# A change to a kernel

A Trainium2 kernel in raw Bass. Each change is traced through the code before it is run; then its result is given, and at the end why.

## The inputs

From the reference program:

~~~python
D_MODEL = 1024
BATCH = 1
SEQ = 1024
DEPTH = 1
MIX_WIDTH = D_MODEL
RWKV_WIDTH = MIX_WIDTH // 2
RWKV_HEAD_DIM = 64
RWKV_HEADS = RWKV_WIDTH // RWKV_HEAD_DIM
RWKV_DECAY_LORA = 64
RWKV_AAA_LORA = 64
RWKV_GATE_LORA = 128
RWKV_GN_EPS = 64e-5
GLA_WIDTH = MIX_WIDTH - RWKV_WIDTH
GLA_HEADS = 4
GLA_DV = GLA_WIDTH // GLA_HEADS
GLA_DK = GLA_DV // 2
GLA_KEY_WIDTH = GLA_HEADS * GLA_DK
GLA_GATE_LORA = 16
GLA_GATE_TEMP = 16.0
GLA_CHUNK = 64
CONV_WIDTH = 3
PLE_DIM = 256
D_FF = -(-8 * D_MODEL // (3 * 256)) * 256
NORM_EPS = 1e-6
RWKV_SPLITS = (RWKV_WIDTH, 2 * RWKV_WIDTH, 3 * RWKV_WIDTH,
               3 * RWKV_WIDTH + 2 * RWKV_DECAY_LORA,
               3 * RWKV_WIDTH + 2 * RWKV_DECAY_LORA + RWKV_AAA_LORA)
RWKV_IN_WIDTH = RWKV_SPLITS[-1] + RWKV_GATE_LORA
GLA_SPLITS = (2 * GLA_KEY_WIDTH + GLA_WIDTH, 2 * GLA_KEY_WIDTH + 2 * GLA_WIDTH)
GLA_IN_WIDTH = GLA_SPLITS[-1] + 2 * GLA_GATE_LORA
IN_WIDTH = RWKV_IN_WIDTH + GLA_IN_WIDTH
GRID_W = 64
def setup_inputs(seed=0):
    out = dict(first_inputs(seed))
    for name, value in second_inputs(seed + 1).items():
        if name != "x":
            out[name + "_2"] = value
    return out
def setup_inputs(seed=0):
    import zlib
    import numpy as np
    out = dict(_drawn_inputs(seed))
    spreads = {}
    factors = {'rwkv_ln_b': 5.857,
     'gla_a_up': 3.0,
     'ple_gate_b': 8.0,
     'ctx_2': 6.264,
     'c_ctx_2': 3.003,
     'b_ada_2': 3.407,
     'norm1_g_2': 8.0,
     'norm2_g_2': 22.074,
     'dw_bias_2': 36.919,
     'conv_ln_g_2': 51.803,
     'conv_ln_b_2': 47.371,
     'rpb_2': 25.1,
     'final_g_2': 21.769}
    for name, (base, spread) in spreads.items():
        noise = np.random.default_rng([zlib.crc32(name.encode()), seed]).standard_normal(out[name].shape)
        drawn = base * np.exp(spread * noise) if base else spread * noise
        out[name] = __import__('jax').numpy.asarray(drawn.astype(out[name].dtype))
    for name, factor in factors.items():
        out[name] = (out[name] * factor).astype(out[name].dtype)
    return out
~~~

## The kernel

This version passes the check below. Parts that the changes do not touch are left out, as marked.

~~~python
import math
from contextlib import ExitStack
import numpy as np
import concourse.bass as bass
from concourse import mybir
F32 = mybir.dt.float32
F32R = mybir.dt.float32r
ALU = mybir.AluOpType
ACTF = mybir.ActivationFunctionType
AX = mybir.AxisListType
PART = 128
TOK = 1024
HALF = 512
D = 1024
DC = D // PART
CH = 64
NBLK = TOK // PART
RW = 512
# ... lines 19 to 23 left out
GLEV = LEVELS
# ... lines 25 to 27 left out
CTX = 256
HEADS = 8
GRID = 64
ROWS = TOK // GRID
WIN_R, WIN_C = 8, 16
RPB_R, RPB_C = 2 * WIN_R - 1, 2 * WIN_C - 1
TAPS = 31
# ... lines 35 to 37 left out
def constants():
# ... lines 39 to 53 left out
        ps, pq = pos[:, None], pos[None, :]
# ... lines 55 to 86 left out
    inv = (np.float32(10000.0) ** (-np.arange(n, dtype=f) / n)).astype(f)
# ... lines 88 to 103 left out
    def one(self, *name):
        self.n += 1
        if name:
            self.at[name] = self.n
        return self.sem, self.step
# ... lines 109 to 121 left out
    def wait_ge(self, *marks):
        for counter, n in marks:
            if counter.real and n > self.seen.get(counter, 0):
                self.seen[counter] = n
                self.e.wait_ge(counter.sem, n * counter.step)
# ... lines 127 to 130 left out
def two(x):
    return x.rearrange("p (h t) -> p h t", h=2)
def half(h):
    return slice(h * HALF, (h + 1) * HALF)
def blk(n):
    return slice(n * PART, (n + 1) * PART)
# ... lines 137 to 154 left out
class Kernel:
    def __init__(self, nc, ins, out):
# ... lines 157 to 162 left out
        self.sp = self.engine("sp", nc.sync)
        self.engines = (self.pe, self.act, self.dve, self.pool, self.sp)
        self.t_misc, self.t_h, self.t_st, self.t_in = (self.transfer(n) for n in ("t_misc", "t_h", "t_st", "t_in"))
# ... lines 166 to 174 left out
        self.ps = nc.alloc_psum_tensor("ps", [PART, 8, HALF], F32)
        self.room, self.made, self.also = 0, 0, {}
        self.dram = {}
        for n, shape in (("h", (NBLK, PART, D)), ("rows", (4, D)), ("la", (NBLK, PART, 512)), ("sg", (2, NBLK + 1, PART, RW)), ("lo", (3, PART, TOK)),
                         ("nd", (2, LANES, PART, CH)), ("zd", (2, 8, 4, 2, 2, 16, 16)), ("v", (PART, 4, TOK)), ("y_gla", (PART, 4, TOK)),
                         ("rpb", (HEADS, RPB_R, GRID, PART))):
            self.dram[n] = nc.dram_tensor(f"{n}_dram", shape, F32, kind="Internal").ap()
# ... lines 182 to 198 left out
    def meet(self, me, name, *more):
        me.at["end", name] = me.n
        if more:
            self.also[name] = more
        me.wait_ge(*(other["end", name] for other in self.engines), *self.also.get(name, ()))
    def col(self, name, k=0, rows=PART):
        at = self.cols_at[name] + k
        return self.cols[0:rows, at:at + 1]
    def bank2(self, j, m=PART, w=HALF):
        return self.ps[0:m, 2 * (j % 2):2 * (j % 2) + 2, 0:w]
# ... lines 209 to 242 left out
        self.base = -(-self.nc.sbuf_base // 32) * 32
        self.cols = sb("cols", [PART, self.nt * PART])
        self.ident, self.ones = sb("ident", [PART, PART]), sb("ones", [PART, PART])
# ... lines 246 to 342 left out
    def put(self, kb, name, shape, dt=F32):
        self.room = self.r0 + int(1024 * kb)
        return self.sb(name, shape, dt)
    def plan_tail(self):
        put, wide, rows = self.put, [PART, DC, TOK], [PART, NBLK, D]
# ... lines 348 to 358 left out
        self.e, self.n3_w, self.g5 = put(136, "e", rows), put(168, "n3_w", row), put(168, "g5", row)
        self.gw, self.gw_h = put(32, "gw", [PART, DC, D]), put(172, "gw_h", [PART, DC, D], F32R)
        self.gw_l, self.pj_l = put(32, "gw_l", [PART, DC, D], F32R), put(104, "pj_l", [PART, 2, D], F32R)
        self.hT = [(put(96 + 8 * k, "hT_h", [PART, DC, PART], F32R), put(100 + 8 * k, "hT_l", [PART, DC, PART], F32R)) for k in range(2)]
        self.b_row, self.ple_w = put(112, "b_row", row), put(116, "ple_w", row)
        self.hx = put(0, "hx_h", wide, F32R), [put(120, "hx_l0", hf, F32R), put(136, "hx_l1", hf, F32R)]
        self.Yc, self.VVe, self.q, self.qr = put(32, "Yc", [PART, 4, TOK]), put(48, "VVe", [PART, NBLK, RW]), put(64, "q", [PART, 4, TOK]), put(80, "qr", [PART, 4, TOK])
        self.hc = [put(80, "hc_h", [PART, DC, CTX], F32R), put(88, "hc_l", [PART, DC, CTX], F32R)]
        self.cw = [[put(at + 4 * k, "cw", row, dt) for k in range(2)] for at, dt in ((96, F32), (112, F32R), (104, F32R))]
        self.kr, self.cp = put(152, "kr", [PART, 4, TOK]), put(168, "cp", [PART, 4, TOK + TAPS - 1])
# ... lines 369 to 375 stand in the diff
        self.Qb, self.Qc, self.ob = put(144, "Qb", [PART, 8, PART]), put(148, "Qc", [PART, 8, PART]), put(28, "ob", [PART, 8, PART])
        self.sc, self.P, self.PT = ([put(at + 3 * k, n, [PART, 768]) for k in range(2)] for n, at in (("sc", 0), ("P", 6), ("PT", 184)))
        self.o2_w, self.o2_h, self.y2_h, self.H2 = put(112, "o2_w", [PART, DC, D]), put(0, "o2_h", [PART, DC, D], F32R), put(64, "y2_h", wide, F32R), put(152, "H2", rows)
        self.o2_l, self.Ya_l, self.Yc_l = put(112, "o2_l", [PART, DC, D], F32R), put(96, "Ya_l", [PART, 4, TOK], F32R), put(32, "Yc_l", [PART, 4, TOK], F32R)
        self.g1_row, self.hs_b, self.g7 = put(144, "g1_row", row), put(148, "hs_b", row), put(200, "g7", row)
        self.hx2 = [(put(48, "hx2_h0", hf, F32R), put(184, "hx2_l0", hf, F32R)), (put(0, "hx2_h1", hf, F32R), put(16, "hx2_l1", hf, F32R))]
        self.hs4_b = [put(96 + 4 * t, "hs4_b", row) for t in range(4)]
        self.f2 = self.mlp_tiles(1, uw=112, ul=112, uh=120, dw=128, dl=128, dh=136, hh=64, hl=72)
        self.relu, self.relu2, self.g2_row, self.fg = put(80, "relu", [PART, TOK]), put(84, "relu2", [PART, TOK]), put(32, "g2_row", row), put(36, "fg", row)
# ... lines 385 to 456 left out
    def pool_program(self):
# ... lines 458 to 461 left out
        self.gla_scan_pool()
        self.meet(self.pool, "gla_out")
        for q in range(32, 96):
            self.ada_pool(q)
        self.meet(self.pool, "rwkv_in")
        self.meet(self.pool, "rwkv_prep")
# ... lines 468 to 474 stand in the diff
    def split_load_sp(self, tag, ring, blocks, j, low=None):
        sp, w = self.sp, blocks[j]
        if j >= 2:
            sp.wait_ge((low or self.dve)[tag, "wl", j - 2])
        kc, m = w.shape[0] // PART, w.shape[1]
        sp.e.dma_start(ring[0][j % 2][:, 0:kc * m].rearrange("p (c n) -> p c n", c=kc), w.rearrange("(c p) n -> p c n", p=PART)) \
            .then_inc(*self.t_w[j % 2].one(tag, "w", j))
# ... lines 482 to 487 left out
    def split_low(self, eng, tag, ring, blocks, j):
        n = blocks[j].shape[0] // PART * blocks[j].shape[1]
        eng.wait_ge(self.act[tag, "wh", j])
        if j >= 2:
            eng.wait_ge(self.pe[tag, j - 2])
        eng.e.tensor_tensor(ring[2][j % 2][:, 0:n], ring[0][j % 2][:, 0:n], ring[1][j % 2][:, 0:n].bitcast(F32), ALU.subtract) \
            .then_inc(*eng.one(tag, "wl", j))
    def split_low_dve(self, tag, ring, blocks, j):
        self.split_low(self.dve, tag, ring, blocks, j)
    def split_pe(self, tag, ring, blocks, x, evac, order, ready={}, after={}, low=None):
        pe, ps, begun = self.pe, self.ps, set()
        for j, h in order:
# ... lines 500 to 506 stand in the diff
            for k in range(kc):
                xh, xl = x(k, h)
                pe.e.matmul(ps[0:m, 2 * (j % 2) + h, :], wh[:, k, :], xh, start=(k == 0), stop=False)
                pe.e.matmul(ps[0:m, 2 * (j % 2) + h, :], wh[:, k, :], xl, start=False, stop=False)
                mm = pe.e.matmul(ps[0:m, 2 * (j % 2) + h, :], wl[:, k, :], xh, start=False, stop=(k == kc - 1))
            if j in begun:
                mm.then_inc(*pe.one(tag, j))
            begun.add(j)
            if (j, h) in after:
# ... lines 516 to 524 left out
    def rsqrt_dve(self, tag, n, sums, op0, c0, op1=None, c1=None, src=None, dst=None):
        dve = self.dve
        v, y, t = (self.st[:, k, 0:n] for k in range(3))
        dve.wait_ge(*sums)
        dve.c.tensor_scalar(v, self.ps[:, 4, 0:n] if src is None else src, c0, c1, op0, op1 if op1 is not None else ALU.bypass).then_inc(*dve.one(tag, "v"))
        dve.wait_ge(self.act[tag, "sqrt"])
        dve.c.reciprocal(y, y).then_inc(*dve.one())
        dve.c.tensor_tensor(t, y, y, ALU.mult).then_inc(*dve.one())
        dve.c.tensor_tensor(t, t, v, ALU.mult).then_inc(*dve.one())
        dve.c.tensor_scalar(t, t, -0.5, 1.5, ALU.mult, ALU.add).then_inc(*dve.one())
        dve.c.tensor_tensor(y if dst is None else dst, y, t, ALU.mult).then_inc(*dve.one(tag, "y"))
# ... lines 536 to 539 left out
    def over_dve(self, tag, cols, tmp):
        dve = self.dve
        nb, heads = cols.shape[1], cols.shape[2]
        wide = tmp[:, 0:nb * PART].rearrange("p (b h w) -> p b h w", b=nb, h=heads)
        dve.c.tensor_copy(wide, cols.unsqueeze(3).to_broadcast([PART, nb, heads, PART // heads])).then_inc(*dve.one(tag, "wide"))
    def over_pe(self, tag, nb, tmp):
        pe = self.pe
        pe.wait_ge(self.dve[tag, "wide"])
        for t in range(nb):
            tr = pe.e.transpose(self.ps[:, 6 + t // 4, (t % 4) * PART:(t % 4 + 1) * PART], tmp[:, blk(t)], self.ident[:])
        tr.then_inc(*pe.one(tag, "over"))
    def token_sums_pe(self, src, sel, col, nb, *name):
        pe = self.pe
        for t in range(nb):
            mm = pe.e.matmul(self.ps[:, 4, col + 2 * t:col + 2 * t + 2], src[:, blk(t)], sel, start=True, stop=True)
        mm.then_inc(*pe.one(*name))
    def setup_sp(self):
        sp = self.sp
        sp.e.dma_start(self.ident[:], self.i["k_ident"]).then_inc(*self.t_misc.one("ident"))
        sp.wait_ge(self.dve["zeroed"])
        for at, k, src in self.columns.rows:
            sp.e.dma_start(self.rows[at % PART:at % PART + k, at // PART, 0:src.shape[1]], src).then_inc(*self.t_misc.one("rows"))
        self.meet(sp, "setup")
    def setup_pe(self):
        pe = self.pe
        pe.wait_ge(self.t_misc["rows"])
        for t in range(self.nt):
            tr = pe.e.transpose(self.ps[:, 0, blk(t)], self.rows[:, t, :], self.ident[:])
        tr.then_inc(*pe.one("cols"))
        self.meet(pe, "setup")
    def setup_dve(self):
        dve = self.dve
        dve.e.memset(self.ones[:], 1.0).then_inc(*dve.one())
# ... lines 573 to 580 left out
    def load_x_pe(self):
        pe = self.pe
        for t in range(NBLK):
# ... lines 584 to 586 left out
            for c in range(DC):
                tr = pe.e.transpose(self.ps[:, 2 * (t % 2) + c // 4, (c % 4) * PART:(c % 4 + 1) * PART], self.x_row[t % 3][:, blk(c)], self.ident[:])
            tr.then_inc(*pe.one("x_t", t))
# ... lines 590 to 599 left out
    def load_x_dve(self):
        dve, at = self.dve, self.cols_at["norm_mix_pre"]
        def low(t):
            dve.wait_ge(self.act["x_h", t])
            self.part_dve(self.xs[1][:, :, blk(t)], self.x_w[t % 2][:], self.xs[0][:, :, blk(t)], "x_l", t)
# ... lines 605 to 616 left out
    def gla_in_sp(self):
        sp, i, blocks = self.sp, self.i, self.gla_blocks()
# ... lines 619 to 625 left out
        for d in range(2):
            sp.e.dma_start(self.g_aup[16 * d:16 * d + 16, 256 * d:256 * d + 256], i["gla_a_up"][0, d]).then_inc(*self.t_misc.one())
            sp.e.dma_start(self.g_ab[:, 256 * d:256 * d + 256], i["gla_a_b"][0, d:d + 1, :].to_broadcast([PART, 256])) \
                .then_inc(*self.t_misc.one("g_ab"))
# ... lines 630 to 640 left out
        sp.e.dma_start(self.dram["la"].rearrange("n p c -> p n c"), self.g_la[:]).then_inc(*self.t_misc.one("la"))
        self.meet(sp, "gla_in", self.t_misc["la"], self.t_h["rpb"])
    def gla_in_pe(self):
        pe, blocks = self.pe, self.gla_blocks()
        def decays(t):
            pe.wait_ge(self.dve["alo"], self.t_misc["g_ab"], self.act["x_inv"])
# ... lines 647 to 650 left out
        after = {(j, 1): (lambda t=j - 2: decays(t)) for j in range(2, 6)}
        after[0, 1] = lambda: self.over_pe("x", NBLK, self.x_w[0][:].rearrange("p a b -> p (a b)"))
# ... lines 653 to 658 left out
    def gla_in_act(self):
        act, at, blocks = self.act, self.cols_at, self.gla_blocks()
        act.e.activation(self.cc[:, :, 0], self.cols[:, at["c_2"]:at["c_2"] + DC], ACTF.Silu).then_inc(*act.one())
        act.e.activation(self.cc[:, :, 1], self.cols[:, at["c_ctx"]:at["c_ctx"] + DC], ACTF.Silu).then_inc(*act.one("cc"))
# ... lines 663 to 668 left out
        act.wait_ge(self.pe["x", "over"])
        act.e.activation(two(self.g_inv[:]), self.ps[:, 6:8, :], ACTF.Copy).then_inc(*act.one("x_inv"))
        act.wait_ge(act["cc"])
        hs = (slice(0, NBLK // 2), slice(NBLK // 2, NBLK))
        for j in range(13):
# ... lines 674 to 676 left out
            if 2 <= j < 10:
                act.wait_ge(self.dve["g_cv", j - 1])
                act.e.activation(self.g_qkv[:, j - 2, :], self.g_cv[(j - 1) % 2][:], ACTF.Silu).then_inc(*act.one("g_s", j - 1))
# ... lines 680 to 696 left out
        dve, blocks = self.dve, self.gla_blocks()
# ... lines 698 to 723 left out
                dve.c.tensor_scalar(o[:], z[:, 0:TOK], self.col("conv", n), None, ALU.mult).then_inc(*dve.one())
                dve.c.scalar_tensor_tensor(out=o[:], in0=z[:, 1:TOK + 1], scalar=self.col("conv", n + 8), in1=o[:], op0=ALU.mult, op1=ALU.add) \
                    .then_inc(*dve.one())
                dve.c.scalar_tensor_tensor(out=o[:], in0=z[:, 2:TOK + 2], scalar=self.col("conv", n + 16), in1=o[:], op0=ALU.mult, op1=ALU.add) \
# ... lines 728 to 746 left out
        sp, i, la = self.sp, self.i, self.dram["la"]
# ... lines 748 to 782 left out
        pe, act, dve, ps = self.pe, self.act, self.dve, self.ps
# ... lines 784 to 822 left out
        pe, ps, Kb, Qs = self.pe, self.ps, self.g_Kb[n % 2], self.g_Qs[n % 2]
# ... lines 824 to 846 left out
    def gla_scan_act(self):
        pe, act, dve, ps = self.pe, self.act, self.dve, self.ps
# ... lines 849 to 866 left out
        for u in range(-2, NSUB):
            n, g = u + 1, u + 2
            if 0 <= u < NSUB - 1:
                act.wait_ge(dve["g_S", u - 1])
                for l in range(4):
                    last = (CH - 1, 0)[l // 2]
                    act.e.activation(self.g_S[(u + 1) % 2][:, l, :], self.g_S[u % 2][:, l, :], ACTF.Copy,
                                     scale=self.g_E[u % 2][:, l, GLEV + 1, last:last + 1]).then_inc(*act.one("g_dec", u))
# ... lines 875 to 893 left out
    def gla_scan_dve(self):
        pe, act, dve, ps = self.pe, self.act, self.dve, self.ps
# ... lines 896 to 901 left out
        def scores(n, d):
            SM, P = self.g_SM[d], self.g_P[n % 2][:, L[d]]
# ... lines 904 to 978 left out
        sp, blocks = self.sp, self.rwkv_blocks()
# ... lines 980 to 992 left out
    def rwkv_in_pe(self):
        blocks = self.rwkv_blocks()
        after = {(j, 1): (lambda g=g: self.ada_sum_pe(g)) for g, j in zip(range(4, 11), (3, 5, 6, 8, 10, 11, 13))}
        after[0, 1] = lambda: self.over_pe("xr", NBLK, self.r_sh[1][:])
# ... lines 997 to 1000 left out
        act, blocks = self.act, self.rwkv_blocks()
# ... lines 1002 to 1017 left out
    def rwkv_in_dve(self):
        dve, blocks = self.dve, self.rwkv_blocks()
# ... lines 1020 to 1024 left out
        for j in range(15):
            dst, mu, rows = self.rwkv_dst(j)
# ... lines 1027 to 1042 left out
        sp, i, sg = self.sp, self.i, self.dram["sg"]
# ... lines 1044 to 1047 left out
        for dst, src in ((self.r_wlo2[:], self.dram["lo"][0]), (self.r_alo2[:], self.dram["lo"][1, 0:CH]), (self.r_hsel[:], i["k_head_sel"]),
                         (self.r_aup[:], i["rwkv_a_up"][0])):
# ... lines 1050 to 1061 left out
    def rwkv_prep_pe(self):
        pe, ps = self.pe, self.ps
        for r, src in enumerate((self.gain[:, 0, :], self.mod[:, 16:24, 0], self.gain[:, 2, :], self.mod[:, 40:48, 0])):
            tr = pe.e.transpose(ps[0:DC, 5, blk(r)], src, self.ident[:])
# ... lines 1066 to 1130 left out
        sp, i, sg, pe, dve = self.sp, self.i, self.dram["sg"], self.pe, self.dve
# ... lines 1132 to 1180 left out
    def rwkv_scan_pe(self):
        pe, act, dve, ps = self.pe, self.act, self.dve, self.ps
        self.meet(pe, "rwkv_const", self.t_misc["r_const"])
        for b in range(NSUB):
            for x in range(4):
                for H in H01:
                    tr = pe.e.matmul(ps[H, b // 2, (b % 2) * 256 + x * CH:(b % 2) * 256 + (x + 1) * CH], self.rkv[H, 8 + x, b * CH:(b + 1) * CH],
# ... lines 1188 to 1191 left out
        for u in range(-2, NSUB):
# ... lines 1193 to 1218 left out
            if n < NSUB:
                for d in range(2):
                    pe.wait_ge(dve["nm", n, d])
                    for x in range(4):
                        for w in range(2):
                            for H in H01:
                                tr = pe.e.matmul(ps[H, 4 * d, x * PART + w * CH:x * PART + (w + 1) * CH], self.BK[H, 4 * d + x, w, :], self.eye[H, :],
# ... lines 1226 to 1273 left out
        pe, act, dve, ps = self.pe, self.act, self.dve, self.ps
# ... lines 1275 to 1311 left out
    def substitute_dve(self, n):
# ... lines 1313 to 1317 left out
        N, Z = self.N16[:, 0], self.Z16[:, 0, 1]
        def both(x, second, first, rest):
            return bass.AP(tensor=x.tensor, offset=x.offset + first, ap=[x.ap[0], [second - first, 2]] + rest)
        for s in range(15):
# ... lines 1322 to 1326 left out
            col = both(N, nn + (q + 1) * 16 + q, p, [[16, k], [0, s + 1]])
# ... lines 1328 to 1331 left out
        pe, act, dve, ps = self.pe, self.act, self.dve, self.ps
# ... lines 1333 to 1401 left out
        sp, i = self.sp, self.i
        for dst, src in ((self.r_hones[:], i["k_head_ones"]), (self.r_hsel2[:], i["k_head_sel"]), (self.r_gup[:], i["rwkv_g_up"][0]),
                         (self.r_sglo2[:], self.dram["lo"][2])):
# ... lines 1405 to 1423 left out
    def rwkv_out_pe(self):
        pe, dve, act = self.pe, self.dve, self.act
        pe.wait_ge(self.t_misc["ro"])
        for c in range(5):
# ... lines 1428 to 1435 left out
            if c:
# ... lines 1437 to 1442 left out
                for t in range(NBLK):
                    tr = pe.e.transpose(self.ps[:, 6 + t // 4, (t % 4) * PART:(t % 4 + 1) * PART], self.r_wide[(c - 1) % 2][:, blk(t)], self.ident[:])
# ... lines 1445 to 1484 left out
        pe, act, dve, ps = self.pe, self.act, self.dve, self.ps
# ... lines 1486 to 1520 left out
        act.e.activation(junk, x, ACTF.Square, accum_out=self.st[:, 0, c]).then_inc(*act.one(tag, "sq", t))
# ... lines 1522 to 1535 left out
    def turn_pe(self, src, bank, *name):
        pe = self.pe
        for c in range(DC):
            tr = pe.e.transpose(self.ps[:, bank + c // 4, (c % 4) * PART:(c % 4 + 1) * PART], src[:, blk(c)], self.ident[:])
# ... lines 1540 to 1559 left out
        sp, i = self.sp, self.i
# ... lines 1561 to 1628 left out
        sp, pe = self.sp, self.pe
# ... lines 1630 to 1653 left out
    def mlp_pe(self, tag, f, nblk, nb, x, read, turn, ready, between=lambda: None):
        pe, act, dve, ps = self.pe, self.act, self.dve, self.ps
        def ups(g, order):
# ... lines 1657 to 1659 left out
            for b, h in order:
# ... lines 1661 to 1666 left out
                for k in range(DC):
                    col = slice(b * D + k * PART, b * D + (k + 1) * PART)
# ... lines 1669 to 1750 left out
    def mlp_dve(self, tag, f, nblk, finish, hidden, add, early, tail=lambda t: None):
# ... lines 1752 to 1810 left out
        sp, i, pe = self.sp, self.i, self.pe
# ... lines 1812 to 1828 left out
    def p_turn_pe(self):
        pe = self.pe
        pe.wait_ge(self.t_in["p"], self.dve["f", "hid", self.LAST])
        for k in range(2):
            for t in range(NBLK):
                tr = pe.e.transpose(self.ps[:, 2 * k + t // 4, (t % 4) * PART:(t % 4 + 1) * PART], self.p_row[:, t, blk(k)], self.ident[:])
            tr.then_inc(*pe.one("p_t", k))
    def ple_pe(self):
# ... lines 1837 to 1844 left out
        for t in range(NBLK):
            if t + 1 < NBLK:
                self.h2_turn_pe(t + 1)
            pe.wait_ge(dve["hT", t], act["n4", "sq", t - 2] if t >= 2 else act["e", NBLK - 2 + t])
# ... lines 1849 to 1857 left out
    def hx_turn_pe(self, t):
        self.pe.wait_ge(self.dve["n5", "hs", t])
        if t:
            self.pe.wait_ge(self.dve["hx", t - 1])
        self.turn_pe(self.e[:, t, :], 6, "n5", "tr", t)
    def h2_high_act(self, t):
        self.act.wait_ge(self.pe["n3", "tr", t])
# ... lines 1865 to 1873 left out
    def hx_low_dve(self, t):
        self.dve.wait_ge(self.act["hx", t])
        self.part_dve(self.hx[1][t // 4][:, :, blk(t % 4)], self.turned(6), self.hx[0][:, :, blk(t)], "hx", t)
    def ple_act(self):
        act, pe, dve = self.act, self.pe, self.dve
        act.wait_ge(self.t_misc["pj"], dve["f", "hl", self.LAST])
# ... lines 1880 to 1890 left out
        for t in range(NBLK):
            act.wait_ge(pe["pp", t])
            act.e.activation(two(self.e[:, t, :]), self.bank2(t), ACTF.Copy).then_inc(*act.one("e", t))
        self.h2_high_act(0)
        self.h2_high_act(1)
        for t in range(NBLK + 1):
# ... lines 1897 to 1899 left out
            if t < NBLK:
                act.wait_ge(dve["gb", t])
                act.e.activation(self.bank2(t), self.bank2(t), ACTF.Sigmoid).then_inc(*act.one("sig", t))
# ... lines 1903 to 1926 left out
    def ple_dve(self):
# ... lines 1928 to 1947 left out
        for t in range(NBLK + 1):
# ... lines 1949 to 1953 left out
            if t < NBLK:
                dve.wait_ge(pe["gate", t])
                dve.c.tensor_tensor(self.bank2(t), self.bank2(t), two(self.b_row[:]), ALU.add).then_inc(*dve.one("gb", t))
            if t >= 2:
                dve.wait_ge(pe["n5", "tr", t - 2])
# ... lines 1959 to 1961 left out
            if t < NBLK:
                dve.wait_ge(act["sig", t])
                dve.c.tensor_tensor(two(self.e[:, t, :]), self.bank2(t), two(self.e[:, t, :]), ALU.mult).then_inc(*dve.one("n4", "u", t))
# ... lines 1965 to 1975 left out
    def ada_act(self, q):
        act, g, k = self.act, q // DC, q % DC
        act.wait_ge(self.t_a[q % 4]["aw", q])
        for who in self.ada_whos(q):
# ... lines 1980 to 1984 left out
            act.e.activation(to[:], self.aw[q % 4][:], ACTF.Copy, scale=self.cc[:, k, who:who + 1]).then_inc(*act.one("ada", q, who))
# ... lines 1986 to 2006 left out
    def ada_bias_dve(self, g):
        dve, b_ada = self.dve, self.cols_at["b_ada_2"] + 4 * g
        dve.wait_ge(self.pe["ada", g])
        for who in range(2 if g < 4 else 1):
            sums = self.ps[:, 4 + g % 2, 8 * who:8 * who + 8].rearrange("p (b two) -> p b two", two=2)[:, :, 0]
            dve.e.tensor_tensor(self.mod[:, 4 * g:4 * g + 4, who], sums, self.cols[:, b_ada:b_ada + 4], ALU.add).then_inc(*dve.one("ada", g))
    def ada_gain_dve(self):
        dve, at = self.dve, self.cols_at
        for k, (g, sc, who) in enumerate((("norm1_g_2", 8, 0), ("norm1_g_2", 8, 1), ("norm2_g_2", 32, 0))):
            dve.c.scalar_tensor_tensor(out=self.gain[:, k, :], in0=self.mod[:, sc:sc + DC, who], scalar=1.0, in1=self.cols[:, at[g]:at[g] + DC],
                                       op0=ALU.add, op1=ALU.mult).then_inc(*dve.one("gain", k))
# ... lines 2018 to 2035 stand in the diff
        for h in range(HEADS):
            src = bass.AP(tensor=self.dram["rpb"].tensor, offset=h * RPB_R * GRID * PART + GRID - 1,
                          ap=[[PART - 1, GRID], [GRID * PART, RPB_R], [1, GRID]])
            H = (h % 2) * 64
            sp.e.dma_start(self.bias[H:H + 64, h // 2, :, :], src).then_inc(*self.t_st.one("bias"))
        self.chunks_sp("o2", self.o2_w, "w_out_2")
        self.meet(sp, "mixers2", self.t_in["VV"], self.t_st["bias"])
    def context_pe(self):
        pe = self.pe
        pe.wait_ge(self.dve["c", "hs", 1], self.dve["hx", NBLK - 1])
        for c in range(DC):
            for n in range(2):
                tr = pe.e.transpose(self.ps[:, 4 + c // 2, (c % 2) * CTX + n * PART:(c % 2) * CTX + (n + 1) * PART], self.crow[:, n, blk(c)], self.ident[:])
        tr.then_inc(*pe.one("c_t"))
    def context_product_pe(self, j):
# ... lines 2051 to 2057 stand in the diff
                mm = pe.e.matmul(self.ps[:, 4, 0:CTX], a[:, k, :], self.hc[b][:, k, :], start=(k == 0 and m == 0), stop=(k == DC - 1 and m == 2))
        mm.then_inc(*pe.one("kvc", j))
    def values_turn_pe(self, n):
        pe = self.pe
        pe.wait_ge(self.act["vT", n])
        if n:
            pe.wait_ge(self.act["VV", n - 1])
        for t in range(NBLK):
            pe.e.transpose(self.ps[:, 6 + t // 4, (t % 4) * PART:(t % 4 + 1) * PART], self.vT[n % 2][:, blk(t)], self.ident[:])
# ... lines 2067 to 2102 stand in the diff
        blocks = self.in2_blocks()
        act.wait_ge(dve["n4", "yn", NBLK - 1])
        self.split_high_act("u", self.cw, blocks, 1)
        self.hx_high_act(NBLK - 1)
        act.wait_ge(self.t_in["ctx"])
        for n in range(2):
            self.square_act("n6", n, 56, self.crow[:, n, :], self.glu[:])
        for j in range(20):
            if j == 2:
                act.wait_ge(dve["c_m"], self.t_h["h3", NBLK - 1])
                self.part_act(self.hc[0][:].rearrange("p (b c) t -> p b (c t)", b=4), self.ps[:, 4:8, :], "c_h")
            act.wait_ge(pe["u", j])
            if j + 2 < 20:
                self.split_high_act("u", self.cw, blocks, j + 2)
            if j < 8:
                if j % 2 == 0:
# ... lines 2119 to 2131 stand in the diff
                if n:
# ... lines 2133 to 2140 stand in the diff
            if c == 3:
                act.wait_ge(dve["ln_sq", 1])
            act.e.activation(inv if c == 0 else tmp[:, c % 2, :], self.Yc[:, c, :], ACTF.Square).then_inc(*act.one("ln_sq", c))
# ... lines 2144 to 2150 stand in the diff
        if n < 0:
            return
# ... lines 2153 to 2169 stand in the diff
            y = self.inverse_dve("n6", n, 56)
            dve.c.tensor_scalar(self.crow[:, n, :], self.crow[:, n, :], y, None, ALU.mult).then_inc(*dve.one("c", "hs", n))
        dve.wait_ge(pe["c_t"])
        turned = ps[:, 4:8, :].rearrange("p b (c t) -> p (b c) t", c=2)
        dve.c.tensor_tensor(turned, turned, rep_last(self.gain[:, 1, :].unsqueeze(2), CTX), ALU.mult).then_inc(*dve.one())
        dve.c.tensor_tensor(turned, turned, rep_last(self.mod[:, 0:DC, 1:2], CTX), ALU.add).then_inc(*dve.one("c_m"))
        dve.wait_ge(act["c_h"])
        self.part_dve(self.hc[1][:].rearrange("p (b c) t -> p b (c t)", b=4), ps[:, 4:8, :], self.hc[0][:].rearrange("p (b c) t -> p b (c t)", b=4), "c_l")
        def conv():
            for n in range(4):
                o, x = self.Yc[:, n, :], self.cp[:, n, :]
                dve.c.tensor_scalar(o, x[:, 0:TOK], self.col("dw", n), self.col("dw_bias_2", n), ALU.mult, ALU.add).then_inc(*dve.one())
                yield
                for w in range(1, TAPS):
# ... lines 2184 to 2224 stand in the diff
    @staticmethod
    def windows(t):
        out = []
        for r in (2 * t, 2 * t + 1):
            rs = min(max(r - WIN_R // 2, 0), ROWS - WIN_R)
            out.append((rs, WIN_R - 1 + rs - r))
        return out
    def attention_sp(self):
        sp = self.sp
        sp.e.dma_start(self.cmask[:], self.i["k_col_mask"]).then_inc(*self.t_misc.one())
        sp.e.dma_start(self.aeye[:], self.i["k_stack_eye"]).then_inc(*self.t_misc.one("a_const"))
        self.meet(sp, "attention")
    def attention_pe(self):
        pe, act, dve, ps = self.pe, self.act, self.dve, self.ps
        pe.wait_ge(self.t_misc["a_const"], dve["ob0"])
        def scores(t, u):
# ... lines 2241 to 2247 left out
            pe.e.matmul(ps[:, b + 1, 0:CTX], self.Qc[:, u, :], self.kc[:, u % 4, :], start=True, stop=True).then_inc(*pe.one("sc", t, u))
        def turn_probs(t, u):
# ... lines 2250 to 2254 left out
            for j in range(6):
                tr = pe.e.transpose(ps[:, 4 + j // 4, (j % 4) * PART:(j % 4 + 1) * PART], self.P[u % 2][:, blk(j)], self.ident[:])
            tr.then_inc(*pe.one("PT", t, u))
# ... lines 2258 to 2289 left out
    def attention_act(self):
        pe, act, dve, ps = self.pe, self.act, self.dve, self.ps
        act.wait_ge(dve["ob0"])
        def scale(t, u):
# ... lines 2294 to 2297 left out
            act.e.activation(self.sc[x][:, self.K8:], ps[:, 2 * x + 1, 0:CTX], ACTF.Copy, scale=self.SC).then_inc(*act.one("sc", t, u))
# ... lines 2299 to 2307 left out
        def turned(t, u):
# ... lines 2309 to 2311 left out
            act.e.activation(self.PT[u % 2][:, 0:512], ps[:, 4, :], ACTF.Copy).then_inc(*act.one("PT", t, u))
# ... lines 2313 to 2317 left out
        for t in range(NBLK):
            for n in range(2):
# ... lines 2320 to 2322 left out
                for H in H01:
                    act.e.activation(self.Qc[H, 4 * n:4 * n + 4, H], self.q[H, :, tok:tok + GRID], ACTF.Copy).then_inc(*act.one("Qc", t, n))
# ... lines 2325 to 2336 left out
    def attention_dve(self):
        pe, act, dve, ps = self.pe, self.act, self.dve, self.ps
        for x in (self.Qb, self.Qc, self.ob):
            dve.e.memset(x[:], 0.0).then_inc(*dve.one("ob0"))
        dve.wait_ge(self.t_misc["a_const"])
        for pr in range(4):
            dve.e.tensor_tensor(self.bias[:, pr], self.bias[:, pr], rep(self.cmask[:], RPB_R), ALU.add).then_inc(*dve.one("bias"))
        dve.c
        def softmax(t, u):
# ... lines 2346 to 2349 left out
            dve.e.scalar_tensor_tensor(out=self.sc[x][:, 0:self.K8].rearrange("p (r c) -> p r c", c=GRID),
                                       in0=ps[:, 2 * x, :].rearrange("p (r c) -> p r c", c=GRID), scalar=self.SC,
                                       in1=self.bias[:, u % 4, off:off + WIN_R, :], op0=ALU.mult, op1=ALU.add).then_inc(*dve.one("sc", t, u))
# ... lines 2353 to 2359 left out
        def normalise(t, n):
            sums = self.sm[:, 4 * n:4 * n + 4]
            dve.wait_ge(act["exp", t, 4 * n + 3])
            dve.e.reciprocal(sums, sums).then_inc(*dve.one())
# ... lines 2364 to 2371 left out
        for t in range(NBLK):
            for n in range(2):
# ... lines 2374 to 2376 left out
                for H in H01:
                    dve.e.tensor_copy(self.Qb[H, 4 * n:4 * n + 4, H], self.qr[H, :, tok:tok + GRID]).then_inc(*dve.one("Qb", t, n))
# ... lines 2379 to 2388 left out
        sp, i = self.sp, self.i
# ... lines 2390 to 2537 left out
        sp, out = self.sp, self.out.rearrange("b (n p) c -> n p (b c)", p=PART)
# ... lines 2539 to 2560 left out
~~~

## The check

Each version is built for the chip and then run in the instruction-level simulator with its race detector on. The run must end, and the outputs must be finite and agree with the reference within bounds. A version can fail by a data race, a semaphore race, a deadlock, NaN or inf, wrong values, a read of memory that it has not written, or a refusal by the build. The simulator fills memory that was never written with NaN and refuses most reads of bytes that still belong to an earlier tile. The race detector takes semaphore waits and drains, with what follows from them, as order. Queue order serves between TensorE's matmuls and transposes, except in the row-tile case below; on another engine it does not order a compute instruction's write after an earlier compute instruction's read, whatever the distance. It also counts as data races, when nothing orders them, two engines on one PSUM bank and 32-partition quadrant, reads included; two matmuls from different row tiles of one tiling mode into one bank and quadrant; and two Pool instructions in which different Q7 cores both read or both write the same 16 partitions, the cores being counted from each operand's start partition. A wait on an engine's compute instruction covers its earlier compute instructions. Most reads of SBUF or PSUM bytes last written under another tensor's name are refused, padding included.

## Change 1, to the kernel above

~~~diff
--- before.py
+++ after.py
@@ -369,7 +369,7 @@
         self.glu, self.vcT = put(184.5, "glu", [PART, TOK]), put(201, "vcT", [PART, CTX])
         self.vT = [self.glu, put(188.5, "vT", [PART, TOK])]
         self.kc, self.vc, self.crow, self.swap = put(192.5, "kc", [PART, 4, CTX]), put(196.5, "vc", [PART, 2, RW]), put(192.5, "crow", [PART, 2, D]), put(200.5, "swap", [PART, PART])
-        self.rope = [put(4 * n, "rope", [PART, TOK]) for n in range(3)]
+        self.rope = put(184.5, "cos", [PART, TOK]), put(188.5, "sin", [PART, TOK])
         self.VVo, self.bias, self.Ya = put(14, "VVo", [PART, NBLK - 1, RW]), put(168, "bias", [PART, 4, RPB_R, GRID]), put(96, "Ya", [PART, 4, TOK])
         self.cmask, self.aeye = put(183, "cmask", [PART, GRID]), put(183.25, "aeye", [PART, CH])
         self.mx, self.sm = put(183.5, "mx", [PART, 8]), put(183.75, "sm", [PART, 8])
@@ -468,7 +468,7 @@
         self.rwkv_scan_pool()
         self.rwkv_out_pool()
         self.ple_pool()
-        self.mixers2_pool()
+        self.meet(self.pool, "mixers2")
         self.meet(self.pool, "attention")
         self.mix2_pool()
         self.mlp2_pool()
@@ -500,7 +500,7 @@
             kc, m = blocks[j].shape[0] // PART, blocks[j].shape[1]
             wh, wl = (ring[n][j % 2][:, 0:kc * m].rearrange("p (c n) -> p c n", c=kc) for n in (1, 2))
             if j not in begun:
-                pe.wait_ge((low or self.dve)[tag, "wl", j])
+                pe.wait_ge((low(j) if low else self.dve)[tag, "wl", j])
                 if j >= 2:
                     pe.wait_ge(evac(j - 2))
             pe.wait_ge(*ready.get((j, h), ()))
@@ -2018,18 +2018,19 @@
     def in2_blocks(self):
         w = self.i["w_in_2"][0]
         glu = [w[:, at + PART * g:at + PART * (g + 1)] for g in range(4) for at in (2048, 1536)]
-        return glu + [w[:, PART * n:PART * (n + 1)] for n in range(12)]
+        return glu + [w[:, PART * n:PART * (n + 1)] for n in (8, 9, 10, 11, 4, 5, 6, 7, 0, 1, 2, 3)]
     def mixers2_sp(self):
         sp, i, pe, act, dve = self.sp, self.i, self.pe, self.act, self.dve
         blocks = self.in2_blocks()
         sp.e.dma_start(self.crow[:], i["ctx_2"].rearrange("a (n p) c -> p (a n) c", p=PART)).then_inc(*self.t_in.one("ctx"))
         sp.e.dma_start(self.swap[:], i["k_swap"]).then_inc(*self.t_misc.one("swap"))
         for j in range(2, 20):
-            self.split_load_sp("u", self.cw, blocks, j, self.pool)
+            self.split_load_sp("u", self.cw, blocks, j, self.pool if j == 2 else self.dve)
+            if j == 15:
+                sp.wait_ge(pe["VV", 3])
+                sp.e.dma_start(self.rope[0][:], i["k_rope_cos"]).then_inc(*self.t_misc.one())
+                sp.e.dma_start(self.rope[1][:], i["k_rope_sin"]).then_inc(*self.t_misc.one("rope"))
         sp.wait_ge(pe["u", 19])
-        sp.e.dma_start(self.rope[1][:], i["k_rope_cos"]).then_inc(*self.t_misc.one())
-        sp.e.dma_start(self.rope[2][:], i["k_rope_sin"]).then_inc(*self.t_misc.one("rope"))
-        sp.wait_ge(act["VV", 3])
         sp.e.dma_start(self.VVo[0:64], self.VVe[64:128, 0:NBLK - 1, :]).then_inc(*self.t_in.one())
         sp.e.dma_start(self.VVo[64:128], self.VVe[0:64, 1:NBLK, :]).then_inc(*self.t_in.one("VV"))
         sp.wait_ge(dve["ln_sum"])
@@ -2051,7 +2052,7 @@
         pe = self.pe
         wh, wl = (self.cw[n][j % 2][:].rearrange("p (c n) -> p c n", c=DC) for n in (1, 2))
         pe.wait_ge(self.dve["c_l"])
-        if j > 12:
+        if j > 8:
             pe.wait_ge(self.act["kvc", j - 1])
         for k in range(DC):
             for m, (a, b) in enumerate(((wh, 0), (wh, 1), (wl, 0))):
@@ -2067,36 +2068,47 @@
         for t in range(2):
             tr = pe.e.transpose(self.ps[:, 5, blk(t)], self.vcT[:, blk(t)], self.ident[:])
         tr.then_inc(*pe.one("VV", n))
+    def swap_pe(self, c, src):
+        pe, base = self.pe, 4 + 2 * (c % 2)
+        pe.wait_ge(self.t_misc["swap"])
+        if 4 <= c < 6:
+            pe.wait_ge(self.act["kvc", 15], self.act["u", 8 + c], self.act["VV", 3])
+        else:
+            pe.wait_ge(self.dve["rope", c + 2 if c < 2 else c - 2], self.act["u", 16 + c if c < 4 else 8 + c])
+        for h in range(2):
+            mm = pe.e.matmul(self.ps[:, base + h, :], self.swap[:], src[:, half(h)], start=True, stop=True)
+        mm.then_inc(*pe.one("rope", c))
     def mixers2_pe(self):
         pe, ps, act, dve = self.pe, self.ps, self.act, self.dve
         blocks = self.in2_blocks()
         def evac(j):
             return dve["u", j] if j < 8 and j % 2 else act["u", j]
-        after = {(j, 0): (lambda j=j: self.context_product_pe(j)) for j in range(12, 20)}
+        after = {(j, 0): (lambda j=j: self.context_product_pe(j)) for j in range(8, 16)}
         after[0, 0] = lambda: self.hx_turn_pe(NBLK - 2)
         after[1, 0] = lambda: self.hx_turn_pe(NBLK - 1)
         after[1, 1] = self.context_pe
-        for n in range(3):
-            after[17 + n, 1] = lambda n=n: self.values_turn_pe(n)
+        for n in range(4):
+            after[9 + n, 1] = lambda n=n: self.values_turn_pe(n)
+        after[17, 1] = lambda: self.swap_pe(4, self.kr[:, 0, :])
+        after[18, 1] = lambda: self.swap_pe(5, self.kr[:, 1, :])
         self.split_pe("u", self.cw, blocks, lambda k, h: (self.hx[0][:, k, half(h)], self.hx[1][h][:, k, :]), evac, self.half_first(blocks),
-                      {(0, 0): [dve["hx", 3]], (0, 1): [dve["hx", 7]]}, after, low=self.pool)
-        self.values_turn_pe(3)
-        pe.wait_ge(dve["ln_sum"], act["VV", 3])
+                      {(0, 0): [dve["hx", 3]], (0, 1): [dve["hx", 7]]}, after, low=lambda j: dve if j else self.pool)
+        pe.wait_ge(dve["ln_sum"], act["u", 18])
         for h in range(2):
-            mm = pe.e.matmul(ps[:, 6 + h, :], self.ones[:], self.qr[:, 0, half(h)], start=True, stop=True)
+            mm = pe.e.matmul(ps[:, h, :], self.ones[:], self.qr[:, 0, half(h)], start=True, stop=True)
         mm.then_inc(*pe.one("ln_mean"))
-        pe.wait_ge(dve["ln_sq", 3])
-        self.token_sums_pe(self.qr[:, 1, :], self.ones[:, 0:2], 0, NBLK, "ln", "sums")
-        self.over_pe("ln", NBLK, self.qr[:, 2, :])
-        pe.wait_ge(dve["conv", 3], self.t_misc["swap"])
-        for c in range(8):
-            src = self.q[:, c, :] if c < 4 else self.kr[:, c - 4, :]
-            base = 4 + 2 * (c % 2)
-            if c >= 2:
-                pe.wait_ge(dve["rope", c - 2])
-            for h in range(2):
-                mm = pe.e.matmul(ps[:, base + h, :], self.swap[:], src[:, half(h)], start=True, stop=True)
-            mm.then_inc(*pe.one("rope", c))
+        self.swap_pe(6, self.kr[:, 2, :])
+        self.swap_pe(7, self.kr[:, 3, :])
+        pe.wait_ge(dve["ln_sq", 3], act["u", 19])
+        for t in range(NBLK):
+            mm = pe.e.matmul(ps[:, 2, 2 * t:2 * t + 2], self.qr[:, 1, blk(t)], self.ones[:, 0:2], start=True, stop=True)
+        mm.then_inc(*pe.one("ln", "sums"))
+        pe.wait_ge(dve["ln", "wide"])
+        for t in range(NBLK):
+            tr = pe.e.transpose(ps[:, t // 4, (t % 4) * PART:(t % 4 + 1) * PART], self.qr[:, 2, blk(t)], self.ident[:])
+        tr.then_inc(*pe.one("ln", "over"))
+        for c in range(4):
+            self.swap_pe(c, self.q[:, c, :])
         self.meet(pe, "mixers2")
     def mixers2_act(self):
         act, pe, dve = self.act, self.pe, self.dve
@@ -2119,13 +2131,8 @@
                     if j:
                         act.wait_ge(dve["u", j - 1])
                     act.e.activation(two(self.glu[:]), self.bank2(j), ACTF.Sigmoid).then_inc(*act.one("u", j))
-            elif j < 16:
-                dst = self.q[:, j - 8, :] if j < 12 else self.kr[:, j - 12, :]
-                act.e.activation(two(dst), self.bank2(j), ACTF.Copy).then_inc(*act.one("u", j))
-                if j >= 12:
-                    act.e.activation(self.kc[:, j - 12, :], self.ps[:, 4, 0:CTX], ACTF.Copy).then_inc(*act.one("kvc", j))
-            else:
-                n = j - 16
+            elif j < 12:
+                n = j - 8
                 if n >= 1:
                     self.values_out_act(n - 2)
                 act.e.activation(two(self.vT[n % 2][:]), self.bank2(j), ACTF.Copy).then_inc(*act.one("u", j))
@@ -2133,8 +2140,13 @@
                     act.wait_ge(pe["VV", n - 1])
                 act.e.activation(self.vcT[:], self.ps[:, 4, 0:CTX], ACTF.Copy).then_inc(*act.one("kvc", j))
                 act.at["vT", n] = act.n
-        self.values_out_act(2)
-        self.values_out_act(3)
+            else:
+                dst = self.q[:, j - 16, :] if j >= 16 else self.kr[:, j - 12, :]
+                act.e.activation(two(dst), self.bank2(j), ACTF.Copy).then_inc(*act.one("u", j))
+                if j < 16:
+                    act.e.activation(self.kc[:, j - 12, :], self.ps[:, 4, 0:CTX], ACTF.Copy).then_inc(*act.one("kvc", j))
+                if j < 14:
+                    self.values_out_act(j - 10)
         inv, tmp = self.qr[:, 1, :], self.qr[:, 2:4, :]
         for c in range(4):
             act.wait_ge(dve["ln_y", c])
@@ -2144,7 +2156,8 @@
         self.rsqrt_act("ln", 2 * NBLK)
         for c in range(4):
             act.wait_ge(dve["conv", c])
-            act.e.activation(self.Yc[:, c, :], self.Yc[:, c, :], ACTF.Silu).then_inc(*act.one("conv", c))
+            act.e.activation(self.Yc[:, c, :], self.Yc[:, c, :], ACTF.Silu, scale=self.col("conv_ln_g_2", c), bias=self.col("conv_ln_b_2", c)) \
+                .then_inc(*act.one("conv", c))
         self.meet(act, "mixers2")
     def values_out_act(self, n):
         act = self.act
@@ -2153,17 +2166,13 @@
         act.wait_ge(self.pe["VV", n])
         act.e.activation(self.VVe[:, :, blk(n)], self.turned(6), ACTF.Copy).then_inc(*act.one())
         act.e.activation(self.vc[:, :, blk(n)], self.ps[:, 5, 0:CTX].rearrange("p (a c) -> p a c", a=2), ACTF.Copy).then_inc(*act.one("VV", n))
-    def mixers2_pool(self):
-        pool, blocks = self.pool, self.in2_blocks()
-        for j in range(1, 20):
-            self.split_low(pool, "u", self.cw, blocks, j)
-        self.meet(pool, "mixers2")
     def mixers2_dve(self):
         act, pe, dve, ps = self.act, self.pe, self.dve, self.ps
         pad = TAPS // 2
         dve.wait_ge(pe["n5", "tr", NBLK - 1])
         self.shift_dve(6, 0, "n5", "sh", NBLK - 1)
         self.hx_low_dve(NBLK - 1)
+        self.split_low_dve("u", self.cw, self.in2_blocks(), 1)
         dve.e.memset(self.cp[:, :, 0:pad], 0.0).then_inc(*dve.one())
         dve.e.memset(self.cp[:, :, pad + TOK:], 0.0).then_inc(*dve.one())
         for n in range(2):
@@ -2184,41 +2193,52 @@
                     dve.c.scalar_tensor_tensor(out=o, in0=x[:, w:w + TOK], scalar=self.col("dw", n + 4 * w), in1=o, op0=ALU.mult, op1=ALU.add) \
                         .then_inc(*dve.one())
                     yield
+        def rope(c):
+            src, dst = (self.q[:, c, :], self.qr[:, c, :]) if c < 4 else (self.kr[:, c - 4, :], self.kr[:, c - 4, :])
+            base = 4 + 2 * (c % 2)
+            dve.wait_ge(pe["rope", c], self.t_misc["rope"])
+            dve.e.tensor_tensor(ps[:, base:base + 2, :], ps[:, base:base + 2, :], two(self.rope[1][:]), ALU.mult).then_inc(*dve.one())
+            dve.e.tensor_tensor(dst, src, self.rope[0][:], ALU.mult).then_inc(*dve.one())
+            dve.c.tensor_tensor(two(dst), two(dst), ps[:, base:base + 2, :], ALU.add).then_inc(*dve.one("rope", c))
         taps = conv()
-        for g in range(4):
-            dve.wait_ge(pe["u", 2 * g + 1], act["u", 2 * g])
-            dve.e.tensor_tensor(two(self.cp[:, g, pad:pad + TOK]), two(self.glu[:]), self.bank2(1), ALU.mult).then_inc(*dve.one("u", 2 * g + 1))
-            for _ in range(14 if g < 3 else 4 * TAPS - 42):
+        for s in range(20):
+            dve.wait_ge(pe["u", s])
+            if s + 2 < 20:
+                self.split_low_dve("u", self.cw, self.in2_blocks(), s + 2)
+            if s < 8 and s % 2:
+                g = s // 2
+                dve.wait_ge(act["u", s - 1])
+                dve.e.tensor_tensor(two(self.cp[:, g, pad:pad + TOK]), two(self.glu[:]), self.bank2(1), ALU.mult).then_inc(*dve.one("u", s))
+            for _ in range((0, 7, 7, 7, 7, 7, 7, 7, 8, 8, 8, 8, 8, 8, 8, 8, 8, 3, 0, 0)[s]):
                 next(taps)
+            if s == 17:
+                break
         mean, inv, tmp = self.qr[:, 0, :], self.qr[:, 1, :], self.qr[:, 2:4, :]
-        dve.wait_ge(pe["u", 19])
         dve.c.tensor_tensor(mean, self.Yc[:, 0, :], self.Yc[:, 1, :], ALU.add).then_inc(*dve.one())
         dve.c.tensor_tensor(mean, mean, self.Yc[:, 2, :], ALU.add).then_inc(*dve.one())
         dve.c.tensor_tensor(mean, mean, self.Yc[:, 3, :], ALU.add).then_inc(*dve.one("ln_sum"))
+        rope(4)
+        rope(5)
         dve.wait_ge(pe["ln_mean"])
         for c in range(4):
             y, sq = self.Yc[:, c, :], inv if c == 0 else tmp[:, c % 2, :]
-            dve.c.scalar_tensor_tensor(out=two(y), in0=ps[:, 6:8, :], scalar=-1.0 / RW, in1=two(y), op0=ALU.mult, op1=ALU.add) \
+            dve.e.scalar_tensor_tensor(out=two(y), in0=ps[:, 0:2, :], scalar=-1.0 / RW, in1=two(y), op0=ALU.mult, op1=ALU.add) \
                 .then_inc(*dve.one("ln_y", c))
-            if c:
-                dve.wait_ge(act["ln_sq", c])
-                dve.c.tensor_tensor(inv, inv, sq, ALU.add).then_inc(*dve.one("ln_sq", c))
-        self.rsqrt_dve("ln", 2 * NBLK, [pe["ln", "sums"]], ALU.mult, 1.0 / RW, ALU.add, 1e-6)
+            if c >= 2:
+                dve.wait_ge(act["ln_sq", c - 1])
+                dve.c.tensor_tensor(inv, inv, tmp[:, (c - 1) % 2, :], ALU.add).then_inc(*dve.one("ln_sq", c - 1))
+        dve.wait_ge(act["ln_sq", 3])
+        dve.c.tensor_tensor(inv, inv, tmp[:, 1, :], ALU.add).then_inc(*dve.one("ln_sq", 3))
+        rope(6)
+        self.rsqrt_dve("ln", 2 * NBLK, [pe["ln", "sums"]], ALU.mult, 1.0 / RW, ALU.add, 1e-6, src=ps[:, 2, 0:2 * NBLK])
         self.over_dve("ln", self.st[:, 1, 0:2 * NBLK].rearrange("p (b two) -> p b two", two=2)[:, :, 0:1], tmp[:, 0, :])
+        rope(7)
         dve.wait_ge(pe["ln", "over"])
         for c in range(4):
             y = self.Yc[:, c, :]
-            dve.c.tensor_tensor(two(y), two(y), ps[:, 6:8, :], ALU.mult).then_inc(*dve.one())
-            dve.c.tensor_scalar(y, y, self.col("conv_ln_g_2", c), self.col("conv_ln_b_2", c), ALU.mult, ALU.add).then_inc(*dve.one("conv", c))
-        dve.wait_ge(self.t_misc["rope"])
-        t1, cos, sin = (self.rope[n][:] for n in range(3))
-        for c in range(8):
-            src, dst = (self.q[:, c, :], self.qr[:, c, :]) if c < 4 else (self.kr[:, c - 4, :], self.kr[:, c - 4, :])
-            base = 4 + 2 * (c % 2)
-            dve.wait_ge(pe["rope", c])
-            dve.c.tensor_tensor(two(t1), ps[:, base:base + 2, :], two(sin), ALU.mult).then_inc(*dve.one())
-            dve.c.tensor_tensor(dst, src, cos, ALU.mult).then_inc(*dve.one())
-            dve.c.tensor_tensor(dst, dst, t1, ALU.add).then_inc(*dve.one("rope", c))
+            dve.e.tensor_tensor(two(y), two(y), ps[:, 0:2, :], ALU.mult).then_inc(*dve.one("conv", c))
+        for c in range(4):
+            rope(c)
         self.meet(dve, "mixers2")
     SC = 64 ** -0.5
     K8 = WIN_R * GRID
~~~

### Trace

1. Hunks in order.
- Plan: `rope` becomes `cos` at 184.5 KiB and `sin` at 188.5 KiB, over `glu`/`vT[0]` and `vT[1]`.
- `pool_program`: `mixers2_pool` becomes a bare `meet`.
- `split_pe`: `low` is now a function of j.
- `in2_blocks`: values become j=8..11, keys 12..15, queries 16..19.
- `mixers2_sp`: `wl` waits go to DVE from j=3; rope tables load after j=15; the wait `act["VV", 3]` goes.
- `context_product_pe`: threshold 8.
- `swap_pe` is new, on banks 4-7; LayerNorm sums move to banks 0-2.
- `mixers2_act`: branches reordered; Silu takes gain and bias.
- `mixers2_pool` is removed.
- `mixers2_dve`: lower parts, taps and rope interleaved.

2. Rope tables. Cos covers 184.5-188.5, sin 188.5-192.5, and `kc` starts at 192.5, so nothing overlaps there. SP loads them after `sp.wait_ge(pe["VV", 3])`. The last readers of `vT[0]` and `vT[1]` are the transposes of `values_turn_pe(2)` and `(3)`, both covered. Could that wait stall the ring? VV 3 runs after (12,1), and blocks up to 15 are already loaded, so it does not.

3. Lower parts. DVE does j=1 before its loop, then j=s+2 at trip s. Trip 0 makes `wl` 2, trip 6 makes `wl` 8, trip 7 makes `wl` 9, trip 17 makes `wl` 19. PE takes j=0 from Pool and the rest from DVE. SP takes Pool's mark only for j=2, which waits `wl` 0. The producers agree with the waits.

4. Taps. The counts sum to 0+56+7·... by hand: s=1..7 gives 49, s=8..16 gives 72, s=17 gives 3, total 124 = 4·31. Tap 1 at s=1 comes after group 0 is written; group 1 starts at tap 32, while s=1..4 provide 28 and group 1 is written at s=3. Group 2 starts at tap 63, written at s=5; group 3 is written at s=7. Every source precedes its use.

5. Values on ACT and PE. For n=0..3 ACT writes `vT[n%2]` at j=8..11. `values_turn_pe(n)` follows (9+n, 1). At j=10 `values_out_act(0)` waits VV 0 before `vT[0]` is rewritten for n=2, and j=11 does the same for `vT[1]`. At j=12 and 13 come values 2 and 3. `values_turn_pe(3)` needs `act["VV", 2]`, made at ACT's j=12 after `pe["u", 12]`, which precedes that turn. No cycle shows.

6. The first value write deserves its own question, because `self.vT = [self.glu, ...]`: at j=8 ACT writes `self.vT[0]`, the very bytes of `glu`. Who last reads `glu`? DVE at s=7: `dve.e.tensor_tensor(two(self.cp[:, 3, ...]), two(self.glu[:]), self.bank2(1), ALU.mult)`, marked `("u", 7)`. Before the change this write sat at j=16, far after. What orders it now?
- ACT's direct wait on DVE is `act.wait_ge(dve["u", j - 1])` under `j % 2 == 0` with j<8, so its last is `dve["u", 5]` at j=6.
- In the new `elif j < 12` branch n=0, so `if n >= 1` skips `values_out_act`, and nothing precedes the copy into `vT[0]`.
- ACT waits `pe["u", 8]`. PE for block 8 waits `dve["u","wl", 8]` and `evac(6)`, which is `act["u", 6]`. `wl` 8 is issued by DVE at s=6, before the s=7 product. `dve["u", 7]` is first asked for by block 9, through `evac(7)`.

7. Could the order of `half_first` put (9,0) before (8,1), so that `pe["u", 8]` covers `evac(7)`? Its body is left out. The printed hooks decide: `context_product_pe(9)` runs after (9,0) and waits `act["kvc", 8]`, and ACT makes that only after `pe["u", 8]`. Were (9,0) ahead of (8,1), that would be a cycle. The old code had the same hook for 12 and 13, so its passing run excludes such pairing there. In the sequential order, `pe["u", 8]` carries no DVE mark beyond `wl` 8.

8. Other paths to the same order: `split_high_act` for block 10 runs at ACT's j=8, before the copy. Its body is left out, but its load is issued by SP after `wl` 8 (`wl[j-2]`), again from s=6. The product's later marks, such as `wl` 10 at s=8, guard only later blocks. `context_product_pe(8)` waits only `c_l`, made before the loop. So DVE's read of `glu` at s=7 and ACT's write at j=8 stay unordered. The Trainium skill says in the architecture overview that engines have their own instruction streams and synchronize only through semaphores, so program position across ACT and DVE gives nothing.

9. In time the two can also come close: after `pe["u", 7]` DVE first splits block 9 over 1024 columns, then multiplies from PSUM, while PE needs 48 matmuls for block 8.

10. Remaining places. Swap 4 and 5 wait `kvc` 15, `u` 12/13 and VV 3 for banks 4-7; kr index c-4 matches j=12,13. `ln_mean` on banks 0-1 waits `act["u", 18]`; sums on bank 2 wait `act["u", 19]`. `mean` over `hc_h` (80 KiB) is written after `pe["u", 17]`, past `kvc` 15. VVo's DMA after `pe["u", 19]` inherits VV 3 through `swap_pe(4)`. These close.

11. Forecast: the fault is the write of `vT[0]` at j=8 against the DVE product of group 3 still reading `glu`. No printed wait orders them, and the race detector judges order, so a data race should be reported first. The remaining doubt is the unseen bodies of `split_high_act` and `half_first`.

Verdict before the run: it fails with a data race (chance of passing: 14 in 100).

### Result

The version deadlocked.

~~~text
DeadlockException: Deadlock detected!
simulate(): machine quiescent with 47 timeline(s) still parked — deadlock:
  core 0 I-1210: parked on SemWait { wait: SyncWait { sync_type: semaphore, id: 102, ant_name: Some("dve"), wait_mode: sem_ge_imm, wait_value: Some(2145), wait_reg: None }, receive_overhead_ns: 0 }
  core 0 I-14403: parked on SemWait { wait: SyncWait { sync_type: semaphore, id: 102, ant_name: Some("dve"), wait_mode: sem_ge_imm, wait_value: Some(2145), wait_reg: None }, receive_overhead_ns: 29 }
~~~

## Trying a fix

The message, cut to two of 47 timelines, shows two waits for `dve` at 2145. Likely these are PE's and SP's waits for `wl` 1: SP asks for it before loading block 3. In `mixers2_dve`, `split_low_dve(..., 1)` stands behind the wait for `pe["n5", "tr", NBLK - 1]`. PE makes that turn in `after[1, 0]`, after (1,0), whose matmuls need `wl` 1. The added DVE call closes this cycle; Pool formerly made `wl` 1 independently. The split must precede the wait. `swap_pe` holds another cycle: `c + 2` makes swaps 0 and 1 await ropes 2 and 3, which need later swaps; the banks' previous users are ropes 6 and 7. Separately, ACT's first `vT[0]` write needs `dve["u", 7]`, as step 6 found.

~~~diff
--- before.py
+++ after.py
@@ -2075,5 +2075,5 @@
             pe.wait_ge(self.act["kvc", 15], self.act["u", 8 + c], self.act["VV", 3])
         else:
-            pe.wait_ge(self.dve["rope", c + 2 if c < 2 else c - 2], self.act["u", 16 + c if c < 4 else 8 + c])
+            pe.wait_ge(self.dve["rope", c + 6 if c < 2 else c - 2], self.act["u", 16 + c if c < 4 else 8 + c])
         for h in range(2):
             mm = pe.e.matmul(self.ps[:, base + h, :], self.swap[:], src[:, half(h)], start=True, stop=True)
@@ -2136,4 +2136,6 @@
                 if n >= 1:
                     self.values_out_act(n - 2)
+                else:
+                    act.wait_ge(dve["u", 7])
                 act.e.activation(two(self.vT[n % 2][:]), self.bank2(j), ACTF.Copy).then_inc(*act.one("u", j))
                 if n:
@@ -2170,8 +2172,8 @@
         act, pe, dve, ps = self.act, self.pe, self.dve, self.ps
         pad = TAPS // 2
+        self.split_low_dve("u", self.cw, self.in2_blocks(), 1)
         dve.wait_ge(pe["n5", "tr", NBLK - 1])
         self.shift_dve(6, 0, "n5", "sh", NBLK - 1)
         self.hx_low_dve(NBLK - 1)
-        self.split_low_dve("u", self.cw, self.in2_blocks(), 1)
         dve.e.memset(self.cp[:, :, 0:pad], 0.0).then_inc(*dve.one())
         dve.e.memset(self.cp[:, :, pad + TOK:], 0.0).then_inc(*dve.one())
~~~

ACT makes `wh` 1 before `hx_high_act(NBLK - 1)`, so DVE can now give `wl` 1 before the last turn. The low buffer overlays `hT_l`, whose last PE read is covered by `gate` 7. Ropes 6 and 7 precede swaps 0 and 1. The new ACT wait asks for a product fed by `pe["u", 7]` and `act["u", 6]`, behind DVE's split of block 9, which needs the `wh` 9 that ACT makes at j=7; all of these come before ACT's copy at j=8, so it adds no cycle. Left-out bodies and the untested rearrangement of banks and buffers remain the risk. Chance of passing: 77 in 100.

The patched version passed the check.

The run confirms that the three hunks together end the deadlock and pass the check; no hunk was tested alone, and the patched version was not run on a chip. The patch cures both cycles and keeps the change. The wait for `dve["u", 7]` orders ACT's first write of `vT[0]`, and with it what follows in ACT's program, behind the product that reads `glu`. That the last reader of `hT_l` there is `gate` 7 rests on left-out lines.

## Why change 1 failed

An in-order engine cannot reach a mark that sits behind a wait depending on that mark. The rule comes from the code: each engine runs its own program in order, and `split_pe` asks for `wl` at the first touch of a block. Before the change Pool's queue, which had no wait for the last turn, protected block 1. The same rule decides `swap_pe`: a wait for a free bank must cover the bank's previous user in PE's order, 4 to 7 and then 0 to 3, by a mark that needs no swap issued behind that wait.

A chip would hang too: the Trainium skill's page on debugging hangs names unsatisfiable semaphore waits as a cause.

The trace in hindsight. Step 3 stopped short. It noted "DVE does j=1 before its loop", matched the producers and closed, without asking what DVE must pass before that line.

Step 10 missed the other cycle. It checked swaps 4 and 5 and did not evaluate `c + 2 if c < 2` for c=0 and c=1. That this cycle would hang alone is not run.

The race of steps 6 to 8 was not what the run met, since the simulator stopped earlier. It was not shown by a run of its own, but the printed lines support it, and the patched version waits for `dve["u", 7]` before the copy into `vT[0]`. Step 11 ranked this race first although a certain deadlock precedes it. In step 4 "0+56+7·..." is a slip; 49+72+3 = 124 is right.

To carry over. When work moves from one engine's queue to another's, list the waits that stand above its new place and check that none needs a mark made after the consumer of that work. When a loop is reordered, evaluate each index formula in its waits for every trip of the new order.
